# A change to a kernel

A Trainium2 kernel in Tile for eight cores. Each change is traced through the code before it is run; then its result is given, and at the end why.

## The inputs

From the reference program:

~~~python
D_MODEL = 1024
BATCH = 1
SEQ = 1024
DEPTH = 1
D_MIX = D_MODEL
MLA_HEADS = 4
MLA_NOPE = 128
MLA_ROPE = 64
MLA_QK = MLA_NOPE + MLA_ROPE
MLA_V = 128
MLA_Q_LORA = 384
MLA_KV_LORA = 256
DIFF_HEADS = 4
DIFF_DQK = 64
DIFF_DV = 2 * DIFF_DQK
IN_MLA = MLA_Q_LORA + MLA_KV_LORA + MLA_ROPE
IN_DIFF_Q = DIFF_HEADS * 2 * DIFF_DQK
IN_DIFF_V = DIFF_HEADS * DIFF_DV
IN_COLS = IN_MLA + 2 * IN_DIFF_Q + IN_DIFF_V
ROPE_THETA = 10000.0
Q_BLOCK = 128
RMS_EPS = 1e-6
PEER_HEADS = 8
PEER_NKEYS = 128
PEER_EXPERTS = PEER_NKEYS * PEER_NKEYS
PEER_DK_HALF = 128
PEER_TOPK = 16
PEER_CHUNK = 128
ADA_INIT = 0.2
kernel_name = "hybrid_mla_diffattn_peer_adaln"
_drawn_inputs = setup_float32
def setup_float32(seed: int = 0) -> dict:
    key = jax.random.key(0)
    keys = iter(jax.random.split(key, 40))
    def nrm(shape, scale):
        return jax.random.normal(next(keys), shape, jnp.float32) * scale
    def gain(shape):
        return 1.0 + nrm(shape, 0.02)
    L = DEPTH
    return {
        'x': nrm((BATCH, SEQ, D_MODEL), 1.0),
        'c': nrm((BATCH, D_MODEL), 1.0),
        'ada_w': nrm((L, D_MODEL, 6 * D_MODEL), ADA_INIT * D_MODEL ** -0.5),
        'ada_b': nrm((L, 6 * D_MODEL), 0.02),
        'norm1_g': gain((L, D_MODEL)),
        'w_in': nrm((L, D_MODEL, IN_COLS), D_MODEL ** -0.5),
        'mla_q_lat_g': gain((L, MLA_Q_LORA)),
        'mla_w_q_up': nrm((L, MLA_Q_LORA, MLA_HEADS * MLA_QK), MLA_Q_LORA ** -0.5),
        'mla_kv_lat_g': gain((L, MLA_KV_LORA)),
        'mla_w_kv_up': nrm((L, MLA_KV_LORA, MLA_HEADS * (MLA_NOPE + MLA_V)), MLA_KV_LORA ** -0.5),
        'mla_q_g': gain((L, MLA_QK)),
        'mla_k_g': gain((L, MLA_QK)),
        'diff_q_g': gain((L, DIFF_DQK)),
        'diff_k_g': gain((L, DIFF_DQK)),
        'diff_lq1': nrm((L, DIFF_DQK), 0.1),
        'diff_lk1': nrm((L, DIFF_DQK), 0.1),
        'diff_lq2': nrm((L, DIFF_DQK), 0.1),
        'diff_lk2': nrm((L, DIFF_DQK), 0.1),
        'diff_subln_g': gain((L, DIFF_DV)),
        'w_out': nrm((L, D_MIX, D_MODEL), D_MIX ** -0.5),
        'norm2_g': gain((L, D_MODEL)),
        'peer_w_q': nrm((L, D_MODEL, PEER_HEADS * 2 * PEER_DK_HALF), D_MODEL ** -0.5),
        'peer_sub_keys': nrm((L, PEER_HEADS, 2, PEER_NKEYS, PEER_DK_HALF), PEER_DK_HALF ** -0.5),
        'peer_u': nrm((L, PEER_EXPERTS, D_MODEL), D_MODEL ** -0.5),
        'peer_v': nrm((L, PEER_EXPERTS, D_MODEL), PEER_HEADS ** -0.5),
    }
def setup_float32(seed=0):
    import zlib
    import numpy as np
    out = dict(_drawn_inputs(seed))
    spreads = {}
    factors = {'ada_b': 3.459,
     'norm1_g': 8.0,
     'mla_q_lat_g': 8.0,
     'mla_w_q_up': 6.224,
     'mla_kv_lat_g': 8.0,
     'mla_w_kv_up': 3.774,
     'mla_q_g': 8.0,
     'mla_k_g': 8.0,
     'diff_q_g': 8.0,
     'diff_k_g': 8.0,
     'diff_lq1': 64.0,
     'diff_lk1': 8.0,
     'diff_lq2': 8.0,
     'diff_lk2': 4.58,
     'diff_subln_g': 59.139,
     'norm2_g': 8.0,
     'peer_u': 2.927}
    for name, (base, spread) in spreads.items():
        noise = np.random.default_rng([zlib.crc32(name.encode()), seed]).standard_normal(out[name].shape)
        drawn = base * np.exp(spread * noise) if base else spread * noise
        out[name] = __import__('jax').numpy.asarray(drawn.astype(out[name].dtype))
    for name, factor in factors.items():
        out[name] = (out[name] * factor).astype(out[name].dtype)
    return out
def setup_inputs():
    return {k: jnp.asarray(v).astype(jnp.bfloat16) for k, v in setup_float32(0).items()}
~~~

## The kernel

This version passes the check below. Parts that the changes do not touch are left out, as marked.

~~~python
import math
import numpy as np
from concourse import mybir
import concourse.bass as bass
from concourse.masks import make_identity
F32 = mybir.dt.float32
BF = mybir.dt.bfloat16
FH = mybir.dt.float16
I32 = mybir.dt.int32
U32 = mybir.dt.uint32
ALU = mybir.AluOpType
AF = mybir.ActivationFunctionType
AX = mybir.AxisListType
ET = mybir.EngineType
G = [list(range(8))]
ALLC = ("core_a", "core_b", "hbm")
EPS = 1e-6
NP_ = 8
def input_shard_spec():
    return {
        "ada_w": (None, None, ALLC),
        "ada_b": (None, ALLC),
    }
def rope_np():
    half = 32
    inv = 1.0 / (np.float32(10000.0) ** (np.arange(half, dtype=np.float32) / np.float32(half)))
    ang = np.arange(1024, dtype=np.float32)[:, None] * inv[None, :].astype(np.float32)
    return np.ascontiguousarray(np.concatenate([np.cos(ang), np.sin(ang)], axis=1).astype(np.float32))
def flag_np():
    f = np.zeros((8, 128, 4), np.float32)
    f[0:4, :, 0] = 1.0
    f[0:4, :, 2:4] = 1.0
    f[4:8, 0:64, 0] = 1.0
    f[4:8, :, 1] = 1.0
    f[4:8, 64:128, 3] = 1.0
    return np.ascontiguousarray(f.reshape(1024, 4))
def kernel(tc, ins, outs):
    nc = tc.nc
    V, S, PO, PE, SY = nc.vector, nc.scalar, nc.gpsimd, nc.tensor, nc.sync
    DI = mybir.DependencyInfo
    SYNC = DI(mybir.DependencyClass.Sync, mybir.DependencyReason.DATA)
    NOSYNC = DI(mybir.DependencyClass.NoSync, mybir.DependencyReason.DATA)
    def after(bi, other, how=SYNC):
        tc.add_manual_dep(bi.ins, other.ins.name, how, reason="order")
    chain = []
    depth = [2]
    def bulk(out, in_):
        bi = SY.dma_start(out=out, in_=in_)
        if len(chain) >= depth[0]:
            after(bi, chain[-depth[0]])
        chain.append(bi)
    def exchange(dst, src, stream=None, **kw):
        with tc.collective(replica_groups=G, shared_outs=[dst], sems=1, stream=stream) as cc:
            inc = cc.remote_dma_broadcast_einops(dst, src, remote_sem=cc.sems[0], **kw)
            cc.wait_inc(cc.sems[0], inc, acquire=[dst])
    rope_d = nc.inline_tensor(rope_np(), name="rope_tab")
    flag_d = nc.inline_tensor(flag_np(), name="flag_tab")
    with tc.sbuf_pool(name="per", bufs=1) as per, tc.psum_pool(name="psum", bufs=1) as pp, \
            tc.tile_pool(name="dram", bufs=1, space=bass.MemoryType.DRAM) as dr:
        g2_d = dr.tile([1, 1024], F32, name="g2_d")
        def big(shape, dt=F32):
            return pp.tile(shape, dt, name="big", tag="big", bufs=2)
        def us(shape, dt=F32):
            return pp.tile(shape, dt, name="us", tag="us", bufs=2)
        def sm(shape, dt=F32):
            return pp.tile(shape, dt, name="sm", tag="sm", bufs=2)
        idF = per.tile([128, 128], F32, name="idF")
        idB = per.tile([128, 128], BF, name="idB")
        idH = per.tile([128, 128], FH, name="idH")
# ... lines 70 to 72 left out
        maskB = per.tile([128, 128], BF, name="maskB")
# ... lines 74 to 76 left out
        onesB = per.tile([128, 128], BF, name="onesB")
        V.memset(onesB[:], 1.0 / 1024.0)
        onesF = per.tile([128, 128], F32, name="onesF")
        V.memset(onesF[:], 1.0)
        iotaI = per.tile([128, 128], I32, name="iotaI")
        PO.iota(iotaI[:], [[1, 128]], base=0, channel_multiplier=0)
        iotaB = per.tile([128, 128], BF, name="iotaB")
        V.tensor_copy(iotaB[:], iotaI[:])
        eT = per.tile([128, 64], F32, name="eT")
        PO.memset(eT[:], math.e)
        x2T = per.tile([128, 8, 128], F32, name="x2T")
        h2T = per.tile([128, 2, 8, 64], FH, name="h2T")
        modall = per.tile([128, 8, 6], F32, name="modall")
        prm = per.tile([128, 38], F32, name="prm")
        epsT = per.tile([128, 1], F32, name="epsT")
        V.memset(epsT[:], EPS)
        wA = per.tile([128, 8, 2240], BF, name="wA", tag="A")
        skT = per.tile([128, 16, 128], BF, name="skT")
        h2x = [per.tile([128, 8, 512 - 256 * i], FH, name=f"h2x{i}") for i in range(2)]
        mu = tc.alloc_tile_pool(name="mu", bufs=1, side="left")
        uTs = [mu.tile([128, 8, 8, 128], BF, name=f"uT{i}", tag=f"uT{i}") for i in range(2)]
        mg = tc.alloc_tile_pool(name="mg", bufs=1, side="left")
        fr = tc.alloc_tile_pool(name="front", bufs=1, side="right")
        f1 = tc.alloc_tile_pool(name="front1", bufs=1, side="left")
        if True:
            SL = 5 * 128
            snd = f1.tile([128, 8, SL], FH, name="snd")
            crow = f1.tile([8, 128], BF, name="crow")
# ... lines 105 to 107 left out
            prow = f1.tile([16, 128], BF, name="prow")
            prow0 = f1.tile([14, 128], BF, name="prow0")
            S.dma_start(out=prow0[0:6, :], in_=ins["ada_b"][0].rearrange("(b p) -> b p", p=128))
            for h in range(3):
                a_ = mg.tile([128, 8, 256], BF, name="ada", tag="ust", bufs=8)
# ... lines 113 to 115 left out
            xt = f1.tile([128, 1024], BF, name="xt")
            xo = fr.tile([128, 1024], BF, name="xo")
# ... lines 118 to 120 left out
            rope = f1.tile([128, 64], F32, name="rope")
            PO.dma_start(out=rope[:], in_=rope_d[bass.ds(pid * 128, 128), :])
            flg = fr.tile([128, 8], F32, name="flg")
# ... lines 124 to 131 left out
            gq = f1.tile([128, 4, 64], BF, name="gq")
# ... lines 133 to 135 left out
            lq = f1.tile([128, 4, 64], BF, name="lq")
# ... lines 137 to 139 left out
            wqu = f1.tile([128, 3, 768], BF, name="wqu")
            wku = f1.tile([128, 2, 1024], BF, name="wku")
# ... lines 142 to 154 left out
            sk_rows = fr.tile([128, 16, 128], BF, name="sk_rows")
# ... lines 156 to 159 left out
            silu = f1.tile([128, 8], FH, name="silu")
# ... lines 161 to 169 left out
            ab = f1.tile([128, 14], F32, name="ab")
            V.tensor_copy(ab[:], ps0[:])
            modm = fr.tile([128, 6], F32, name="modm")
# ... lines 173 to 177 left out
            st = f1.tile([128, 64], F32, name="st")
            tt = f1.tile([128, 64], F32, name="tt")
            def f4(w, tag):
                return f1.tile([128, w], F32, name="f4", tag=tag, bufs=1)
            def rsqrt(y, x, t):
                S.activation(t, x, AF.Ln, bias=epsT[:])
                return S.activation(y, t, AF.Exp, scale=-0.5)
            def weave(a, b):
                for i in range(max(len(a), len(b))):
                    for l in (a, b):
                        if i < len(l):
                            l[i]()
            xh = f1.tile([128, 1024], FH, name="xh")
# ... lines 191 to 197 left out
            def heat(n, ps=us):
                warm = ps([128, 512])
                for i in range(n):
                    PE.matmul(warm[:], lhsT=idB[:], rhs=wv[:, 0:512], start=True, stop=True)
# ... lines 202 to 205 left out
            a1 = f1.tile([128, 8], F32, name="a1")
            V.scalar_tensor_tensor(out=a1[:], in0=sc1, scalar=1.0, in1=n1g, op0=ALU.add, op1=ALU.mult)
            hT = f1.tile([128, 8, 128], FH, name="hT")
# ... lines 209 to 215 left out
            lamt = f1.tile([128, 8], F32, name="lamt")
            jk = f1.tile([128, 704], BF, name="jk")
            nlam = f1.tile([128, 1], F32, name="nlam")
            a2 = fr.tile([128, 8], F32, name="a2")
            Cg = f1.tile([128, 4, 64], FH, name="Cg")
            Sg = f1.tile([128, 4, 64], FH, name="Sg")
            gs = f1.tile([128, 4, 64], F32, name="gs")
            qkg = f1.tile([128, 1], F32, name="qkg")
# ... lines 224 to 226 left out
            def params():
                ps = sm([128, 16], BF)
                PE.transpose(ps[:], prow[:], idB[0:16, 0:16])
                V.tensor_copy(prm[:, 14:30], ps[:])
            def tables():
                ops = [lambda i=i: V.tensor_scalar(out=gs[:, i, :], in0=gq[:, i, :], scalar1=scl[i], scalar2=None,
                                                   op0=ALU.mult) for i in range(4)]
                ops += [lambda: V.tensor_mul(Cg[:, :, 0:32], gs[:, :, 0:32], cosb),
                        lambda: V.tensor_mul(Cg[:, :, 32:64], gs[:, :, 32:64], cosb),
                        lambda: V.tensor_mul(Sg[:, :, 32:64], gs[:, :, 0:32], sinb),
                        lambda: V.scalar_tensor_tensor(out=Sg[:, :, 0:32], in0=gs[:, :, 32:64], scalar=-1.0, in1=sinb,
                                                       op0=ALU.mult, op1=ALU.mult),
                        lambda: V.scalar_tensor_tensor(out=qkg[:], in0=prm[:, 28:29], scalar=192.0 ** -0.5,
                                                       in1=prm[:, 29:30], op0=ALU.mult, op1=ALU.mult)]
                return ops
            def flags_a():
                for i in range(2):
                    V.scalar_tensor_tensor(out=jk[:, 0:64], in0=lq[:, 2 * i, :], scalar=1.0, in1=lq[:, 2 * i + 1, :],
                                           op0=ALU.mult, op1=ALU.mult, accum_out=lamt[:, i:i + 1])
                S.activation(lamt[:, 2:4], lamt[:, 0:2], AF.Exp)
                V.scalar_tensor_tensor(out=a2[:], in0=sc2, scalar=1.0, in1=n2g, op0=ALU.add, op1=ALU.mult)
                V.scalar_tensor_tensor(out=flg[:, 5:6], in0=prm[:, 27:28], scalar=0.8, in1=flg[:, 1:2], op0=ALU.mult,
                                       op1=ALU.mult)
            def flags_b():
                V.tensor_sub(lamt[:, 4:5], lamt[:, 2:3], lamt[:, 3:4])
                V.tensor_add(flg[:, 5:6], flg[:, 5:6], flg[:, 2:3])
                V.tensor_scalar(out=nlam[:], in0=lamt[:, 4:5], scalar1=-1.0, scalar2=-0.2, op0=ALU.mult, op1=ALU.add)
                V.tensor_mul(flg[:, 4:5], flg[:, 1:2], nlam[:])
            def proj(dst, lo, hi):
                for k in range(8):
                    PE.matmul(dst, lhsT=hT[:, k, :], rhs=wA[:, k, lo:hi], start=(k == 0), stop=(k == 7))
            ropeo = f1.tile([128, 5, 64], FH, name="ropeo")
            dqk = f1.tile([128, 16, 64], FH, name="dqk")
            pe = f1.tile([128, 5, 64], FH, name="pe")
            def do_rope(out, xin, n, ci, eng):
                tg = "rmv" if eng is V else "rm"
                m1 = f1.tile([128, 512], FH, name="rm", tag=tg, bufs=4)
                m2 = f1.tile([128, 512], FH, name="rm", tag=tg, bufs=4)
# ... lines 265 to 273 left out
            def diff_proj(w):
                pD = us([128, 512])
                proj(pD[:], 704 + 512 * w, 1216 + 512 * w)
                return pD
            sds = {}
            def diff_sq(w, pD):
                sd = f1.tile([128, 512], F32, name="sd", tag="sd", bufs=2)
                S.activation(sd[:], pD[:], AF.Square, scale=1.0 / 8.0)
                sds[w] = sd
            def diff_red(w):
                a = 20 + 8 * w
                V.tensor_reduce(out=st[:, a:a + 8], in_=sds[w][:].rearrange("p (h d) -> p h d", h=8), axis=AX.X, op=ALU.add)
            def diff_scale(w, pD):
                a = 48 + 8 * w
                xd = f1.tile([128, 512], FH, name="xd", tag="xd", bufs=2)
                xdv = xd[:].rearrange("p (h d) -> p h d", h=8)
                V.tensor_tensor(out=xdv, in0=pD[:].rearrange("p (h d) -> p h d", h=8),
                                in1=st[:, a:a + 8].unsqueeze(2).to_broadcast([128, 8, 64]), op=ALU.mult)
                return xdv
# ... lines 293 to 305 left out
            xT = fr.tile([128, 8, 128], BF, name="xT")
            skv_ = skT[:].rearrange("p s (a k) -> p k s a", k=16)
            ut = {}
            def load_u(i):
                bulk(ut[i][:], u_v[:, 2 * i:2 * i + 2, :])
            def fill_u(e, eng):
                t = ut[e // 2]
                pu = us([128, 8, 128], BF)
                for b in range(8):
                    PE.transpose(pu[:, b, :], t[:, e % 2, b * 128:(b + 1) * 128], idB[:])
                if eng is V:
                    V.tensor_copy(uTs[e // 8][:, :, e % 8, :], pu[:])
                else:
                    S.copy(uTs[e // 8][:, :, e % 8, :], pu[:])
            def fill_x():
                pxt = big([128, 8, 128], BF)
                for b in range(8):
                    PE.transpose(pxt[:, b, :], xo[:, b * 128:(b + 1) * 128], idB[:])
                S.copy(xT[:], pxt[:])
            def fill_sk(g_, eng):
                pk = us([128, 8, 128], BF)
                for b in range(8):
                    PE.transpose(pk[:, b, :], sk_rows[:, 8 * g_ + b, :], idB[:])
                (V.tensor_copy if eng is V else S.copy)(skv_[:, 8 * g_:8 * g_ + 8, :, :],
                                                        pk[:].rearrange("p k (s a) -> p k s a", s=16))
            for i in range(8):
                ut[i] = mg.tile([128, 2, 1024], BF, name="ust", tag="ust", bufs=8)
# ... lines 333 to 335 left out
            rcv = fr.tile([128, 8, SL], FH, name="rcv")
            if True:
# ... lines 338 to 349 left out
                lat = f1.tile([128, 640], FH, name="lat")
                latT = f1.tile([128, 5, 128], FH, name="latT")
# ... lines 352 to 393 left out
                qn = f1.tile([128, 4, 128], FH, name="qn")
                kn = f1.tile([128, 4, 128], FH, name="kn")
# ... lines 396 to 447 left out
        ga0 = [mg.tile([128, 4, 4, 8, 16], BF, name="ga", tag="ust", bufs=8) for _ in range(4)]
        ga1 = [mg.tile([128, 8, 2, 8, 16], BF, name="ga", tag="ust", bufs=8) for _ in range(2)]
        ring = [mg.tile([128, 2, 1024], BF, name="ring", tag="ust", bufs=8) for _ in range(2)]
        tk = tc.alloc_tile_pool(name="tk", bufs=1, side="left", reuse_waits="tile")
        at = tc.alloc_tile_pool(name="attn", bufs=1, side="right", reuse_waits="tile")
        if True:
            w_out = at.tile([128, 8, 1024], BF, name="w_out")
# ... lines 455 to 457 left out
            wq = per.tile([128, 8, 2048], BF, name="wq", tag="A")
# ... lines 459 to 461 left out
            q0m = at.tile([128, 8, 128], FH, name="q0m")
            q1m = at.tile([128, 8, 128], FH, name="q1m")
            def qmask(lo):
                eng = PO if lo else V
                for qm, rm_ in ((q0m, rowm), (q1m, row2)):
                    eng.tensor_scalar(out=qm[:, lo:lo + 4, :], in0=rcv[:, lo:lo + 4, 0:128], scalar1=rm_, scalar2=None,
                                      op0=ALU.mult)
            def bd(ap, w=64):
                return ap.unsqueeze(2).to_broadcast([128, 8, w])
            class Tile_:
                pass
            def S_(qi, ws=(0, 1), o_=None):
                nk = qi + 1
                n = nk * 128
                if o_ is None:
                    o_ = Tile_()
                    o_.qi, o_.n = qi, n
                    o_.sg = at.tile([128, 16], F32, name="sg", tag="sg", bufs=4)
# ... lines 480 to 501 left out
            def M_(o_, w=None):
                sa, n = o_.sg, o_.n
                if w is None:
                    V.tensor_reduce(out=sa[:, 0:2], in_=o_.bt[:, :, 0:n], axis=AX.X, op=ALU.max, negate=True)
                else:
                    V.tensor_reduce(out=sa[:, w:w + 1], in_=o_.St[w], axis=AX.X, op=ALU.max, negate=True)
            def E_(o_, ws=(0, 1)):
                if ws[0] == 0:
                    o_.P = at.tile([128, 2, 1024], BF, name="P", tag="P", bufs=2)
                for w in ws:
                    S.activation(o_.P[:, w, 0:o_.n], o_.St[w], AF.Exp, bias=o_.sg[:, w:w + 1],
                                 accum_out=o_.sg[:, 2 + w:3 + w])
            def D_(o_):
                sa = o_.sg
                V.reciprocal(sa[:, 4:6], sa[:, 2:4])
                V.scalar_tensor_tensor(out=sa[:, 6:7], in0=sa[:, 2:3], scalar=nlamh, in1=sa[:, 5:6],
                                       op0=ALU.mult, op1=ALU.mult)
                o_.dg = at.tile([128, 128], BF, name="dg", tag="dg", bufs=2)
                V.tensor_scalar(out=o_.dg[:], in0=idB[:], scalar1=sa[:, 6:7], scalar2=None, op0=ALU.mult)
            def PT_(o_):
                nk = o_.qi + 1
                o_.PT = at.tile([128, 8, 128], BF, name="PT", tag="PT", bufs=2)
                for c0 in range(0, nk, 4):
                    c1 = min(c0 + 4, nk)
                    pt = sm([128, 4, 128])
                    for kb in range(c0, c1):
                        PE.matmul(pt[:, kb - c0, :], lhsT=o_.P[:, 0, kb * 128:(kb + 1) * 128], rhs=idB[:],
                                  start=True, stop=False)
                        PE.matmul(pt[:, kb - c0, :], lhsT=o_.P[:, 1, kb * 128:(kb + 1) * 128], rhs=o_.dg[:],
                                  start=False, stop=True)
                    S.copy(o_.PT[:, c0:c1, :], pt[:, 0:c1 - c0, :])
            def V_(oa, ob_, ps=sm):
                po = ps([128, 2, 128])
                pr = at.tile([128, 8], F32, name="pr", tag="pr", bufs=2)
                of = at.tile([128, 2, 128], F32, name="of", tag="of", bufs=2)
# ... lines 537 to 543 left out
                jo = at.tile([128, 2, 128], BF, name="ob", tag="ob", bufs=2)
# ... lines 545 to 548 left out
            def N_(vr):
                pr = vr[0]
                rsqrt(pr[:, 2:4], pr[:, 0:2], pr[:, 6:8])
            def R1_(vr):
                pr, of, q0 = vr
                V.tensor_scalar(out=pr[:, 4:6], in0=pr[:, 2:4], scalar1=fdiff, scalar2=fmla, op0=ALU.mult, op1=ALU.add)
                ob = at.tile([128, 2, 128], BF, name="ob", tag="ob", bufs=2)
                V.tensor_tensor(out=ob[:], in0=of[:], in1=pr[:, 4:6].unsqueeze(2).to_broadcast([128, 2, 128]),
                                op=ALU.mult)
                return ob, q0
            def R2_(obr, snd2):
                ob, q0 = obr
                pot = sm([128, 2, 128], BF)
                for i in range(2):
                    PE.transpose(pot[:, 1 - i, :], ob[:, i, :], idB[:])
                a = 2 * (q0 % 4)
                return V.tensor_scalar(out=snd2[:, a:a + 4, :].rearrange("p s t -> p (s t)"),
                                in0=pot[:].rearrange("p s t -> p (s t)"), scalar1=gcol, scalar2=None, op0=ALU.mult)
            def mix(snd2):
                mixT = at.tile([128, 8, 64], BF, name="mixT", tag="mixT", bufs=1)
                exchange(mixT[:], snd2[:], rearrange="R p S f -> S p R f")
                return mixT
            rs = {}
            def res1(h, mixT):
                x2v = x2T[:, :, 64 * h:64 * h + 64]
                t1 = rs["t1"] = at.tile([128, 8, 64], F32, name="t1", tag="t1")
                sqb = rs["sqb"] = at.tile([128, 8, 64], BF, name="sqb", tag="sqb")
# ... lines 576 to 586 left out
            def res2(h):
# ... lines 588 to 592 left out
                nw = at.tile([128, 3, 64], F32, name="nw", tag="nw")
                rsqrt(nw[:, 1, :], pss[:], nw[:, 0, :])
                t2 = at.tile([128, 8, 64], F32, name="t2", tag="t2")
# ... lines 596 to 599 left out
                else:
                    hs = at.tile([128, 8, 32], FH, name="hs")
# ... lines 602 to 604 left out
                return hb
            def u_tile(hf, e, fn):
                h2v = h2x[hf][:].rearrange("p r (b t) -> p r b t", b=8)
                pu = us([128, 512])
                for k in range(8):
                    PE.matmul(pu[:], lhsT=uTs[e // 8][:, k, e % 8, :], rhs=h2v[:, :, k, :], start=(k == 0), stop=(k == 7))
                src = pu[:].rearrange("q (r p t) -> q r p t", r=8, p=4)
                S.activation(ga0[e // 4][:, e % 4].rearrange("q p r t -> q r p t"), src, fn)
            def u_pair(i):
                h2v = h2x[1][:].rearrange("p r (b t) -> p r b t", b=8)
                pu = us([128, 2, 256])
                for e in range(2):
                    for k in range(8):
                        PE.matmul(pu[:, e, :], lhsT=uTs[i // 4][:, k, (2 * i + e) % 8, :], rhs=h2v[:, :, k, :], start=(k == 0), stop=(k == 7))
                for e in range(2):
                    S.activation(ga1[i // 4][:, (2 * i + e) % 8].rearrange("q p r t -> q r p t"),
                                 pu[:, e, :].rearrange("q (r p t) -> q r p t", r=8, p=2), AF.Gelu)
            def gelu_fix(i):
                gv = ga0[i][:].rearrange("q e p r t -> q (e p r t)")
                S.activation(gv, gv, AF.Gelu)
            lTs = []
            keys = {}
            def tkA(h):
                qT = tk.tile([128, 16, 64], FH, name="qT", tag="qT", bufs=1)
                pq = big([128, 16, 64])
                for hp in range(16):
                    for k in range(8):
                        PE.matmul(pq[:, hp, :], lhsT=wq[:, k, hp * 128:(hp + 1) * 128], rhs=h2T[:, h, k, :],
                                  start=(k == 0), stop=(k == 7))
                S.copy(qT[:], pq[:])
                keys[h] = qT
            def tkB(h):
                qT = keys[h]
                v16 = tk.tile([128, 8, 16], F32, name="v16", tag="v16")
# ... lines 639 to 644 left out
                key = tk.tile([128, 8, 128], F32, name="key", tag="x2k")
# ... lines 646 to 648 left out
                for j in range(0, 8, 2):
                    yield
                    kt = tk.tile([128, 2, 128], F32, name="kt", tag="kt")
# ... lines 652 to 659 left out
                ii = tk.tile([128, 4, 2, 16], I32, name="ii", tag="ii")
# ... lines 661 to 664 left out
                cand = tk.tile([128, 4, 50], F32, name="cand", tag="cand")
                eid = tk.tile([128, 4, 50], I32, name="eid", tag="eid")
# ... lines 667 to 679 left out
                mx = tk.tile([128, 4], F32, name="mx", tag="mx")
                V.tensor_scalar(out=mx[:], in0=cand[:, :, 0], scalar1=2.0 ** -6, scalar2=None, op0=ALU.add)
                pk_ = tk.tile([128, 4, 50], F32, name="pk_", tag="pk_")
# ... lines 683 to 687 left out
                pick = tk.tile([128, 4, 16], F32, name="pick", tag="pick")
                kt = tk.tile([128, 4, 50], F32, name="kt2", tag="kt")
# ... lines 690 to 696 left out
                if h == 1:
                    eidx = tk.tile([128, 64], I32, name="eidx")
                    V.tensor_scalar(out=eidx[:], in0=pki, scalar1=16383, scalar2=None, op0=ALU.bitwise_and)
                    idx = tk.tile([128, 32], I32, name="idx")
# ... lines 701 to 705 left out
                tmpi = tk.tile([128, 3, 64], I32, name="tmpi", tag="tmpi")
# ... lines 707 to 710 left out
                lst = tk.tile([128, 3, 64], F32, name="lst", tag="eid")
                V.tensor_copy(lst[:, 0:2, :], tmpi[:, 0:2, :])
                keys[h] = (tmpi, lst)
            def tkB2(h, eng):
                tmpi, lst = keys[h]
                pex = tk.tile([128, 4, 16], F32, name="pex", tag="pex")
# ... lines 717 to 722 left out
                zz = tk.tile([128, 8], F32, name="zz", tag="zz")
                if h == 1:
                    den = tk.tile([128, 4, 16], F32, name="den", tag="cand")
# ... lines 726 to 733 left out
                if h == 1:
                    gk = keys["gk"] = tk.tile([128, 32], F32, name="gk")
# ... lines 736 to 739 left out
            def tkC(h):
                lst = keys[h]
                plt = sm([128, 3, 64])
                for i in range(3):
                    for hh in range(2):
                        r_ = slice(64 * hh, 64 * hh + 64)
                        PE.transpose(plt[r_, i, :], lst[r_, i, :], idF[r_, r_])
                lT = tk.tile([128, 3, 64], BF, name="lT", tag="lT", bufs=2)
                V.tensor_copy(lT[:], plt[:])
                lTs.append(lT)
            def run(g, n=1):
                for _ in range(n):
                    next(g, None)
            ID, GE = AF.Identity, AF.Gelu
            with tc.manual_schedule(engines={ET.PE, ET.DVE, ET.Activation}):
                snA = at.tile([128, 8, 64], BF, name="snd2", tag="snd2", bufs=2)
                snB = at.tile([128, 8, 64], BF, name="snd2", tag="snd2", bufs=2)
# ... lines 757 to 884 left out
        if True:
            bk = tc.alloc_tile_pool(name="back", bufs=1, side="right", reuse_waits="tile")
            Grs = []
            cur = {}
            iotaT = bk.tile([128, 128, 8], BF, name="iotaT")
            PO.tensor_copy(iotaT[:], iotaB[:].unsqueeze(2).to_broadcast([128, 128, 8]))
            def row(h, g, i):
                return lTs[h][:, i:i + 1, 8 * g:8 * g + 8].to_broadcast([128, 128, 8])
            def gE(h, g):
                Ah = bk.tile([128, 128, 8], BF, name="Ah", tag="Ah", bufs=2)
                Bh = bk.tile([128, 128, 8], BF, name="Bh", tag="Bh", bufs=2)
                V.tensor_tensor(out=Ah[:], in0=iotaT[:], in1=row(h, g, 0), op=ALU.is_equal)
                V.tensor_tensor(out=Bh[:], in0=iotaT[:], in1=row(h, g, 1), op=ALU.is_equal)
                cur[h, g] = Ah, Bh
            def gM(h, g):
                Ah = cur[h, g][0]
                V.tensor_tensor(out=Ah[:], in0=Ah[:], in1=row(h, g, 2), op=ALU.mult)
            def gD(h, g):
                gE(h, g)
                gM(h, g)
            def gP(h, g):
                if g % 2 == 0:
                    cur["Gs"] = bk.tile([128, 8, 16, 16], BF, name="Gs", tag="Gs", bufs=2)
                Gs = cur["Gs"]
                Gsv = Gs[:].rearrange("p s i t -> p t (s i)")
                Ah, Bh = cur.pop((h, g))
                for c in range(2):
                    pg = sm([128, 4, 128])
                    for q in range(4):
                        PE.matmul(pg[:, q, :], lhsT=Bh[:, :, 4 * c + q], rhs=Ah[:, :, 4 * c + q], start=True, stop=True)
                    o = 8 * (g % 2) + 4 * c
                    S.copy(Gsv[:, o:o + 4, :], pg[:])
                if g % 2 == 1:
                    Gr = bk.tile([128, 8, 256], BF, name="Gr", tag="Gr", bufs=4)
                    exchange(Gr[:], Gs[:].rearrange("p s i t -> p s (i t)"), stream="g", rearrange="R p S f -> S p R f")
                    Grs.append(Gr)
            RING = 6
            acc = bk.tile([128, 32], F32, name="acc")
            hrow = bk.tile([128, 1024], FH, name="hrow")
            ugs = {}
            dk = [0]
            h4 = bk.tile([128, 8, 128], FH, name="h4", tag="pd", bufs=3)
            PO.tensor_copy(h4[:].rearrange("p b (c t) -> p b c t", c=4),
                           h2T[:, 1, :, 32:64].unsqueeze(2).to_broadcast([128, 8, 4, 32]))
            def mk_hrow():
                ph = big([128, 8, 128])
                for b in range(8):
                    PE.matmul(ph[:, b, :], lhsT=h4[:, b, :], rhs=idH[:],
                              start=True, stop=True)
                S.copy(hrow[:], ph[:].rearrange("p b d -> p (b d)"))
            def gath(k):
                ug = ugs[k] = bk.tile([128, 1024], BF, name="ug", tag="ug", bufs=RING)
                PO.indirect_dma_start(ug[:], None, ins["peer_u"][0],
                                      bass.IndirectOffsetOnAxis(ap=keys["idx"][:, k:k + 1].bitcast(U32), axis=0))
            def dots(n):
                for _ in range(n):
                    k = dk[0]
                    if k == 32:
                        return
                    pd = bk.tile([128, 1024], BF, name="pd", tag="pd", bufs=3)
                    if k % 6 == 5:
                        V.scalar_tensor_tensor(out=pd[:], in0=ugs.pop(k)[:], scalar=1.0, in1=hrow[:], op0=ALU.mult,
                                               op1=ALU.mult, accum_out=acc[:, k:k + 1])
                    else:
                        V.tensor_tensor(out=pd[:], in0=ugs.pop(k)[:], in1=hrow[:], op=ALU.mult)
                        S.activation(pd[:], pd[:], AF.Copy, accum_out=acc[:, k:k + 1])
                    if k + RING < 32:
                        gath(k + RING)
                    dk[0] += 1
            m32 = bk.tile([128, 32], BF, name="m32")
# ... lines 955 to 957 left out
            def coefs():
                gl = bk.tile([128, 32], F32, name="gl")
                cf = bk.tile([128, 32], BF, name="cf")
                S.activation(gl[:], acc[:], AF.Gelu)
                V.tensor_tensor(out=cf[:], in0=keys["gk"][:], in1=gl[:], op=ALU.mult)
                dg = keys["dg"] = bk.tile([128, 32, 32], BF, name="dg", tag="pd", bufs=3)
                V.tensor_tensor(out=dg[:], in0=m32[:].unsqueeze(1).to_broadcast([128, 32, 32]),
                                in1=cf[:].unsqueeze(2).to_broadcast([128, 32, 32]), op=ALU.mult)
            vgs = {}
            VRING = 12
            def vslot(k):
                k = k % VRING
                return ring[k // 2][:, k % 2, :] if k < 4 else vgs[0][:, k - 4, :]
            nv = [0]
            ck = [0]
            def vgath(n):
                for _ in range(n):
                    k = nv[0]
                    if k == 32 or k >= ck[0] + VRING:
                        return
                    if k == 4:
                        vgs[0] = mu.tile([128, VRING - 4, 1024], BF, name="vg", tag="uT1")
                    PO.indirect_dma_start(vslot(k), None, ins["peer_v"][0],
                                          bass.IndirectOffsetOnAxis(ap=keys["idx"][:, k:k + 1].bitcast(U32), axis=0))
                    nv[0] += 1
            def sv(n):
                if ck[0] == 0:
                    keys["pq"] = sm([128, 256])
                for _ in range(n):
                    k = ck[0]
                    for j in range(4):
                        PE.matmul(keys["pq"][32 * j:32 * j + 32, :], lhsT=keys["dg"][:, k, :],
                                  rhs=vslot(k)[:, 256 * j:256 * j + 256], start=(k == 0), stop=(k == 31))
                    ck[0] += 1
            g2q = bk.tile([128, 256], F32, name="g2q")
            for j in range(4):
                SY.dma_start(out=g2q[32 * j:32 * j + 32, :],
                             in_=g2_d[0:1, 256 * j:256 * j + 256].to_broadcast([32, 256]))
            def load_x2q():
                x2q = keys["x2q"] = bk.tile([128, 256], F32, name="x2q")
                for j in range(4):
                    S.dma_start(out=x2q[32 * j:32 * j + 32, :], in_=cur["x2k"][96:128, 256 * j:256 * j + 256])
            def sfin():
                pq, x2q = keys["pq"], keys["x2q"]
                yq = bk.tile([128, 512], F32, name="yq", tag="pd", bufs=3)[:, 0:256]
                yb = bk.tile([128, 1024], BF, name="yb", tag="ys", bufs=2)[:, 0:256]
                oq = bk.tile([128, 8, 256], BF, name="oq", tag="Gr", bufs=4)
                V.tensor_tensor(out=yq, in0=pq[:], in1=g2q[:], op=ALU.mult)
                V.tensor_tensor(out=yb, in0=yq, in1=x2q[:], op=ALU.add)
                exchange(oq[:], yb, stream="g", repeat="R p f -> S p R f")
                oqv = outs[0][0][512:1024, :].rearrange("(r u t) (j f) -> u j t r f", r=8, u=2, j=4)
                for j in range(4):
                    (SY if j % 2 else S).dma_start(out=oqv[1, j], in_=oq[32 * j:32 * j + 32, :, :])
            g2b = bk.tile([128, 8, 128], F32, name="g2b")
            g2f = g2b[:].rearrange("p b d -> p (b d)")
            SY.dma_start(out=g2f, in_=g2_d[0:1, :].to_broadcast([128, 1024]))
            def prep_x2():
                x2p = big([128, 8, 128])
                for b in range(8):
                    PE.transpose(x2p[:, b, :], x2T[:, b, :], idF[:])
                x2k = cur["x2k"] = tk.tile([128, 1024], F32, name="x2k", tag="x2k")
                S.copy(x2k[:], x2p[:].rearrange("p b d -> p (b d)"))
            vS_ = []
            def load_v():
                vS = per.tile([128, 16, 1024], BF, name="vS", tag="A")
                v_v = ins["peer_v"][0, bass.ds(spid * 2048, 2048), :].rearrange("(n p) d -> p n d", p=128)
                for i in range(8):
                    bulk(vS[:, 2 * i:2 * i + 2, :], v_v[:, 2 * i:2 * i + 2, :])
                vS_.append(vS)
            vt = {}
            out_v = outs[0][0].rearrange("(h r p q) d -> h p q r d", h=2, r=8, p=4)
            def vpre(p):
                Gv = Grs[p][:].rearrange("p r (e t) -> p e r t", e=16)
                for i, g_ in enumerate(ga1 if p > 3 else ga0):
                    n = 8 if p > 3 else 4
                    gap = g_[:, :, p % 4, :, :]
                    V.tensor_tensor(out=gap, in0=gap, in1=Gv[:, n * i:n * i + n, :, :], op=ALU.mult)
                py = [big([128, 512]), us([128, 512])]
                ys = bk.tile([128, 1024], BF, name="ys", tag="ys", bufs=2)
                vt[p] = [py, ys]
            def vmm(p, hf, e0, e1):
                py = vt[p][0]
                for e in range(e0, e1):
                    ga = ga1[e // 8][:, e % 8, p - 4] if p > 3 else ga0[e // 4][:, e % 4, p]
                    PE.matmul(py[hf][:], lhsT=ga,
                              rhs=vS_[0][:, e, hf * 512:(hf + 1) * 512], start=(e == 0), stop=(e == 15))
            def vys(p, hf):
                py, ys = vt[p][:2]
                V.tensor_tensor(out=ys[:, hf * 512:(hf + 1) * 512], in0=py[hf][:],
                                in1=g2f[:, hf * 512:(hf + 1) * 512], op=ALU.mult)
            def vrs(p, c0, wid):
                if c0 == 0:
                    yr = bk.tile([16, 1024], BF, name="yr", tag="yr", bufs=3)
                    vt[p].append(yr)
                ys, yr = vt[p][1:3]
                ysv, yrv = ys[:, c0:c0 + wid], yr[:, c0:c0 + wid]
                with tc.collective(replica_groups=G, shared_outs=[yrv], shared_ins=[ysv], sems=1, stream=f"rs{(p + c0 // 512) % 2}") as cc:
                    inc = cc.remote_dma_broadcast_einops(yrv, ysv, remote_sem=cc.sems[0],
                                                         reduce="R (S q) f -> S q f", op=ALU.add)
                    cc.wait_inc(cc.sems[0], inc, acquire=[yrv], acquire_for_writing=[ysv])
            def vfin(p, c0, wid):
                yr = vt[p][2]
                yrv = yr[:, c0:c0 + wid]
                if c0 == 0 and p == 0:
                    cur["oa"] = mu.tile([64, 8192], BF, name="oa", tag="uT0")
                oa = cur["oa"][32 * (p % 2):32 * (p % 2) + 16, :]
                for c in range(c0, c0 + wid, 512):
                    x2r = bk.tile([16, 512], F32, name="x2r", tag="ug", bufs=RING)
                    S.dma_start(out=x2r[:], in_=cur["x2k"][16 * p:16 * p + 16, c:c + 512])
                    V.tensor_add(yr[:, c:c + 512], yr[:, c:c + 512], x2r[:])
                oav = oa[:, 8 * c0:8 * c0 + 8 * wid].rearrange("q (r f) -> q r f", r=8)
                exchange(oav, yrv, stream=f"ag{(p + c0 // 512) % 2}", repeat="R p f -> S p R f")
                SY.dma_start(out=out_v[p // 4, p % 4][:, :, c0:c0 + wid], in_=oav)
            with tc.manual_schedule(engines={ET.PE, ET.DVE, ET.Activation, ET.Pool}):
                gD(0, 0)
                tkA(1)
                load_v()
                gD(0, 1)
                u_tile(0, 12, GE)
                gB = tkB(1)
# ... lines 1078 to 1117 left out
                run(gX)
                gP(0, 7)
                vpre(1)
                run(gX)
                dots(1)
                fin = {(3, 0): (0,), (3, 1): (1,), (4, 0): (2,), (4, 1): (3,), (5, 1): (4,)}
                def seq(*fs):
                    def f():
                        for a in fs:
                            a[0](*a[1:])
                    return f
                todo = {(0, 0, 1): seq((tkC, 1)), (1, 0, 0): seq((gD, 1, 0)), (1, 1, 0): seq((gP, 1, 0)),
                        (1, 1, 1): seq((gD, 1, 1)), (2, 0, 1): seq((gP, 1, 1)),
                        (2, 1, 3): seq((prep_x2,), (load_x2q,)), (3, 0, 1): seq((coefs,)),
                        (3, 0, 2): seq((gD, 1, 2)), (3, 1, 0): seq((gD, 1, 3)), (3, 1, 1): seq((gP, 1, 2)),
                        (3, 1, 3): seq((gP, 1, 3))}
                pre = {(1, 0, 2): 2, (2, 0, 2): 3, (3, 0, 3): 4, (4, 1, 1): 5}
                for p in range(6):
                    for hf in range(2):
                        for q in range(4):
                            vmm(p, hf, 4 * q, 4 * q + 4)
                            dots(1)
                            if dk[0] > 31 - RING:
                                vgath(2)
                            if (p, hf, q) > (3, 0, 3):
                                sv(1)
                            if (p, hf, q) in todo:
                                todo[p, hf, q]()
                            if (p, hf, q) in pre:
                                vpre(pre[p, hf, q])
                        vys(p, hf)
                        if p == 5:
                            vrs(p, 512 * hf, 512)
                        for f_ in fin.get((p, hf), ()):
                            vfin(f_, 0, 1024)
                    if p < 5:
                        vrs(p, 0, 1024)
                sv(32 - ck[0])
                vfin(5, 0, 512)
                sfin()
                vfin(5, 512, 512)
        bk.release()
        tk.release()
        mg.release()
        mu.release()
~~~

## The check

Each version is built for the chip and then run in the instruction-level simulator with its race detector on. The run must end, and the outputs must be finite and agree with the reference within bounds. A version can fail by a data race, a semaphore race, a deadlock, NaN or inf, wrong values, a read of memory that it has not written, or a refusal by the build. The simulator fills memory that was never written with NaN and refuses most reads of bytes that still belong to an earlier tile. Tile gives a tile its slot at its first write; tiles of one tag take their slots in the order in which the code first writes them, while other ready work may be reordered; a deadlock over slots is found when the kernel is built. The race detector takes semaphore waits and drains, with what follows from them, as order. Queue order serves between TensorE's matmuls and transposes, except in the row-tile case below; on another engine it does not order a compute instruction's write after an earlier compute instruction's read, whatever the distance. It also counts as data races, when nothing orders them, two engines on one PSUM bank and 32-partition quadrant, reads included; two matmuls from different row tiles of one tiling mode into one bank and quadrant; and two Pool instructions in which different Q7 cores both read or both write the same 16 partitions, the cores being counted from each operand's start partition. A wait on an engine's compute instruction covers its earlier compute instructions. Most reads of SBUF or PSUM bytes last written under another tensor's name are refused, padding included.

## Change 1, to the kernel above

~~~diff
--- before.py
+++ after.py
@@ -744,9 +744,11 @@
                     for hh in range(2):
                         r_ = slice(64 * hh, 64 * hh + 64)
                         PE.transpose(plt[r_, i, :], lst[r_, i, :], idF[r_, r_])
-                lT = tk.tile([128, 3, 64], BF, name="lT", tag="lT", bufs=2)
-                V.tensor_copy(lT[:], plt[:])
-                lTs.append(lT)
+                lT = tk.tile([128, 64], BF, name="lT", tag="lT", bufs=2)
+                lF = tk.tile([128, 3, 64], F32, name="lF", tag="lF", bufs=2)
+                V.tensor_copy(lT[:], plt[:, 1, :])
+                V.tensor_copy(lF[:], plt[:])
+                lTs.append((lT, lF))
             def run(g, n=1):
                 for _ in range(n):
                     next(g, None)
@@ -888,20 +890,16 @@
             cur = {}
             iotaT = bk.tile([128, 128, 8], BF, name="iotaT")
             PO.tensor_copy(iotaT[:], iotaB[:].unsqueeze(2).to_broadcast([128, 128, 8]))
-            def row(h, g, i):
-                return lTs[h][:, i:i + 1, 8 * g:8 * g + 8].to_broadcast([128, 128, 8])
-            def gE(h, g):
-                Ah = bk.tile([128, 128, 8], BF, name="Ah", tag="Ah", bufs=2)
+            def gD(h, g):
+                Ah = bk.tile([128, 8, 128], BF, name="Ah", tag="Ah", bufs=2)
                 Bh = bk.tile([128, 128, 8], BF, name="Bh", tag="Bh", bufs=2)
-                V.tensor_tensor(out=Ah[:], in0=iotaT[:], in1=row(h, g, 0), op=ALU.is_equal)
-                V.tensor_tensor(out=Bh[:], in0=iotaT[:], in1=row(h, g, 1), op=ALU.is_equal)
+                lT, lF = lTs[h]
+                for t in range(8):
+                    V.tensor_scalar(out=Ah[:, t, :], in0=iotaB[:], scalar1=lF[:, 0, 8 * g + t:8 * g + t + 1],
+                                    scalar2=lF[:, 2, 8 * g + t:8 * g + t + 1], op0=ALU.is_equal, op1=ALU.mult)
+                V.tensor_tensor(out=Bh[:], in0=iotaT[:], in1=lT[:].unsqueeze(1)[:, :, 8 * g:8 * g + 8].to_broadcast([128, 128, 8]),
+                                op=ALU.is_equal)
                 cur[h, g] = Ah, Bh
-            def gM(h, g):
-                Ah = cur[h, g][0]
-                V.tensor_tensor(out=Ah[:], in0=Ah[:], in1=row(h, g, 2), op=ALU.mult)
-            def gD(h, g):
-                gE(h, g)
-                gM(h, g)
             def gP(h, g):
                 if g % 2 == 0:
                     cur["Gs"] = bk.tile([128, 8, 16, 16], BF, name="Gs", tag="Gs", bufs=2)
@@ -911,11 +909,11 @@
                 for c in range(2):
                     pg = sm([128, 4, 128])
                     for q in range(4):
-                        PE.matmul(pg[:, q, :], lhsT=Bh[:, :, 4 * c + q], rhs=Ah[:, :, 4 * c + q], start=True, stop=True)
+                        PE.matmul(pg[:, q, :], lhsT=Bh[:, :, 4 * c + q], rhs=Ah[:, 4 * c + q, :], start=True, stop=True)
                     o = 8 * (g % 2) + 4 * c
                     S.copy(Gsv[:, o:o + 4, :], pg[:])
                 if g % 2 == 1:
-                    Gr = bk.tile([128, 8, 256], BF, name="Gr", tag="Gr", bufs=4)
+                    Gr = bk.tile([128, 8, 256], BF, name="Gr", tag="Gr", bufs=3)
                     exchange(Gr[:], Gs[:].rearrange("p s i t -> p s (i t)"), stream="g", rearrange="R p S f -> S p R f")
                     Grs.append(Gr)
             RING = 6
@@ -950,6 +948,8 @@
                         S.activation(pd[:], pd[:], AF.Copy, accum_out=acc[:, k:k + 1])
                     if k + RING < 32:
                         gath(k + RING)
+                    if k % 3 == 2 and (k < 12 or k > 15):
+                        vgath(1)
                     dk[0] += 1
             m32 = bk.tile([128, 32], BF, name="m32")
             V.tensor_copy(m32[0:32, :], idB[0:32, 0:32])
@@ -964,10 +964,12 @@
                 V.tensor_tensor(out=dg[:], in0=m32[:].unsqueeze(1).to_broadcast([128, 32, 32]),
                                 in1=cf[:].unsqueeze(2).to_broadcast([128, 32, 32]), op=ALU.mult)
             vgs = {}
-            VRING = 12
+            VRING = 16
             def vslot(k):
                 k = k % VRING
-                return ring[k // 2][:, k % 2, :] if k < 4 else vgs[0][:, k - 4, :]
+                if k < 4:
+                    return ring[k // 2][:, k % 2, :]
+                return vgs[0][:, k - 4, :] if k < 12 else vgs[k][:]
             nv = [0]
             ck = [0]
             def vgath(n):
@@ -975,8 +977,10 @@
                     k = nv[0]
                     if k == 32 or k >= ck[0] + VRING:
                         return
+                    if 12 <= k < 16:
+                        vgs[k] = bk.tile([128, 1024], BF, name="ug", tag="ug", bufs=RING)
                     if k == 4:
-                        vgs[0] = mu.tile([128, VRING - 4, 1024], BF, name="vg", tag="uT1")
+                        vgs[0] = mu.tile([128, 8, 1024], BF, name="vg", tag="uT1")
                     PO.indirect_dma_start(vslot(k), None, ins["peer_v"][0],
                                           bass.IndirectOffsetOnAxis(ap=keys["idx"][:, k:k + 1].bitcast(U32), axis=0))
                     nv[0] += 1
@@ -994,16 +998,16 @@
                 SY.dma_start(out=g2q[32 * j:32 * j + 32, :],
                              in_=g2_d[0:1, 256 * j:256 * j + 256].to_broadcast([32, 256]))
             def load_x2q():
-                x2q = keys["x2q"] = bk.tile([128, 256], F32, name="x2q")
+                x2q = keys["x2q"] = bk.tile([128, 1024], F32, name="x2q", tag="Gs", bufs=2)[:, 0:256]
                 for j in range(4):
-                    S.dma_start(out=x2q[32 * j:32 * j + 32, :], in_=cur["x2k"][96:128, 256 * j:256 * j + 256])
+                    SY.dma_start(out=x2q[32 * j:32 * j + 32, :], in_=cur["x2k"][96:128, 256 * j:256 * j + 256])
             def sfin():
                 pq, x2q = keys["pq"], keys["x2q"]
                 yq = bk.tile([128, 512], F32, name="yq", tag="pd", bufs=3)[:, 0:256]
                 yb = bk.tile([128, 1024], BF, name="yb", tag="ys", bufs=2)[:, 0:256]
-                oq = bk.tile([128, 8, 256], BF, name="oq", tag="Gr", bufs=4)
+                oq = bk.tile([128, 8, 256], BF, name="oq", tag="Gr", bufs=3)
                 V.tensor_tensor(out=yq, in0=pq[:], in1=g2q[:], op=ALU.mult)
-                V.tensor_tensor(out=yb, in0=yq, in1=x2q[:], op=ALU.add)
+                V.tensor_tensor(out=yb, in0=yq, in1=x2q, op=ALU.add)
                 exchange(oq[:], yb, stream="g", repeat="R p f -> S p R f")
                 oqv = outs[0][0][512:1024, :].rearrange("(r u t) (j f) -> u j t r f", r=8, u=2, j=4)
                 for j in range(4):
@@ -1055,19 +1059,23 @@
                     inc = cc.remote_dma_broadcast_einops(yrv, ysv, remote_sem=cc.sems[0],
                                                          reduce="R (S q) f -> S q f", op=ALU.add)
                     cc.wait_inc(cc.sems[0], inc, acquire=[yrv], acquire_for_writing=[ysv])
-            def vfin(p, c0, wid):
+            def vadd(p, c0, wid):
                 yr = vt[p][2]
-                yrv = yr[:, c0:c0 + wid]
+                for c in range(c0, c0 + wid, 512):
+                    x2r = bk.tile([16, 512], F32, name="x2r", tag="x2r", bufs=2)
+                    S.dma_start(out=x2r[:], in_=cur["x2k"][16 * p:16 * p + 16, c:c + 512])
+                    V.tensor_add(yr[:, c:c + 512], yr[:, c:c + 512], x2r[:])
+            def vag(p, c0, wid):
+                yrv = vt[p][2][:, c0:c0 + wid]
                 if c0 == 0 and p == 0:
                     cur["oa"] = mu.tile([64, 8192], BF, name="oa", tag="uT0")
                 oa = cur["oa"][32 * (p % 2):32 * (p % 2) + 16, :]
-                for c in range(c0, c0 + wid, 512):
-                    x2r = bk.tile([16, 512], F32, name="x2r", tag="ug", bufs=RING)
-                    S.dma_start(out=x2r[:], in_=cur["x2k"][16 * p:16 * p + 16, c:c + 512])
-                    V.tensor_add(yr[:, c:c + 512], yr[:, c:c + 512], x2r[:])
                 oav = oa[:, 8 * c0:8 * c0 + 8 * wid].rearrange("q (r f) -> q r f", r=8)
                 exchange(oav, yrv, stream=f"ag{(p + c0 // 512) % 2}", repeat="R p f -> S p R f")
                 SY.dma_start(out=out_v[p // 4, p % 4][:, :, c0:c0 + wid], in_=oav)
+            def vfin(p, c0, wid):
+                vadd(p, c0, wid)
+                vag(p, c0, wid)
             with tc.manual_schedule(engines={ET.PE, ET.DVE, ET.Activation, ET.Pool}):
                 gD(0, 0)
                 tkA(1)
@@ -1120,7 +1128,6 @@
                 vpre(1)
                 run(gX)
                 dots(1)
-                fin = {(3, 0): (0,), (3, 1): (1,), (4, 0): (2,), (4, 1): (3,), (5, 1): (4,)}
                 def seq(*fs):
                     def f():
                         for a in fs:
@@ -1128,19 +1135,25 @@
                     return f
                 todo = {(0, 0, 1): seq((tkC, 1)), (1, 0, 0): seq((gD, 1, 0)), (1, 1, 0): seq((gP, 1, 0)),
                         (1, 1, 1): seq((gD, 1, 1)), (2, 0, 1): seq((gP, 1, 1)),
-                        (2, 1, 3): seq((prep_x2,), (load_x2q,)), (3, 0, 1): seq((coefs,)),
+                        (3, 0, 1): seq((coefs,), (prep_x2,)),
                         (3, 0, 2): seq((gD, 1, 2)), (3, 1, 0): seq((gD, 1, 3)), (3, 1, 1): seq((gP, 1, 2)),
-                        (3, 1, 3): seq((gP, 1, 3))}
+                        (3, 1, 2): seq((vadd, 0, 0, 1024)), (3, 1, 3): seq((gP, 1, 3), (load_x2q,), (vag, 0, 0, 1024)),
+                        (4, 0, 1): seq((vadd, 1, 0, 1024)), (4, 0, 2): seq((vag, 1, 0, 1024)),
+                        (4, 1, 0): seq((vadd, 2, 0, 1024)), (4, 1, 2): seq((vag, 2, 0, 1024)),
+                        (5, 0, 0): seq((vadd, 3, 0, 1024)), (5, 0, 2): seq((vag, 3, 0, 1024)),
+                        (5, 1, 1): seq((vadd, 4, 0, 1024)), (5, 1, 2): seq((vag, 4, 0, 1024))}
                 pre = {(1, 0, 2): 2, (2, 0, 2): 3, (3, 0, 3): 4, (4, 1, 1): 5}
                 for p in range(6):
                     for hf in range(2):
                         for q in range(4):
                             vmm(p, hf, 4 * q, 4 * q + 4)
                             dots(1)
-                            if dk[0] > 31 - RING:
+                            if dk[0] == 32:
                                 vgath(2)
                             if (p, hf, q) > (3, 0, 3):
                                 sv(1)
+                            if p and (hf, q) == (0, 0):
+                                vrs(p - 1, 0, 1024)
                             if (p, hf, q) in todo:
                                 todo[p, hf, q]()
                             if (p, hf, q) in pre:
@@ -1148,11 +1161,9 @@
                         vys(p, hf)
                         if p == 5:
                             vrs(p, 512 * hf, 512)
-                        for f_ in fin.get((p, hf), ()):
-                            vfin(f_, 0, 1024)
-                    if p < 5:
-                        vrs(p, 0, 1024)
-                sv(32 - ck[0])
+                while ck[0] < 32:
+                    sv(1)
+                    vgath(2)
                 vfin(5, 0, 512)
                 sfin()
                 vfin(5, 512, 512)
~~~

### Trace

1. The hunks, in order.
- tkC: `lT` becomes `[128, 64]` BF (list 1); new `lF` `[128, 3, 64]` F32, tag lF, two slots; `lTs` holds a pair.
- gD: `row`, `gE`, `gM` go; `Ah` is `[128, 8, 128]`, filled by eight `V.tensor_scalar`; `Bh` keeps one `tensor_tensor`.
- gP: `rhs=Ah[:, 4 * c + q, :]`; tag Gr drops from 4 slots to 3, also in `sfin`.
- dots: `vgath(1)` at some `k`. `VRING` goes from 12 to 16; v slots 12 to 15 are ug tiles.
- load_x2q: `x2q` moves to tag Gs, and its DMAs to the SY queue.
- vfin splits into `vadd` and `vag`; `x2r` gets its own tag of two slots.
- Main loop: `vrs(p-1)` moves past the first matmuls of p; `prep_x2`, `load_x2q` and the final parts move in `todo`; the tail alternates `sv(1)` and `vgath(2)`.

2. Is the new Ah the same matrix? Before, `Ah[p, a, t] = (a == l0[p, 8g+t]) * l2`. Now `Ah[p, t, a] = (iotaB[a] == lF[p,0,8g+t]) * lF[p,2,8g+t]`. Both scalars are `[128, 1]` F32 of one dtype, which is what the Trainium skill's VectorE page asks of two pointer scalars. in0, output and scalars are SBUF tiles from partition 0. The matmul reads `Ah[:, 4c+q, :]`, 128 columns, so the product is unchanged. The weight formerly rounded to BF in `lT`; now the F32 weight rounds on the write to `Ah`, the same single rounding. For t = 0, 3, 7 at g = 7 the columns are 56, 59, 63, inside 64. All eight t write all of `Ah` before the matmuls.

3. Does Bh still get list 1? `V.tensor_copy(lT[:], plt[:, 1, :])` takes it, and `lT[:].unsqueeze(1)[:, :, 8*g:8*g+8]` is `[128, 1, 8]`, broadcast to `[128, 128, 8]`. `lF` is written whole by `V.tensor_copy(lF[:], plt[:])`. Two halves (`h` = 0 and 1), two slots each: nothing is recycled. Printed uses of `gE` and `gM` were only inside `gD`; unseen calls are not guessed at.

4. Space. tk: lT goes from 2 x 384 to 2 x 128, minus 512; lF adds 2 x 768 = 1536; net +1024 bytes. bk: Gr minus 4096, x2q minus 1024, x2r plus 2 x 2048 = 4096; net -1024. In the back phase the sum is unchanged. In the attention phase tk is 1 KiB larger beside `at`, whose total cannot be formed from the printed lines; the growth is small.

5. Do three Gr slots suffice? Seven tiles: Gr0 to Gr5, then `oq`. Gr3 is made by `gP(0, 7)` and needs Gr0's slot, last read by `vpre(0)`. From `gP(0, 7)` to the loop every line is printed, and only `vpre(1)` stands there, while `vmm(0,…)` needs `vt[0]`; hence `vpre(0)` precedes `gP(0, 7)`. Gr4 at (2,0,1) needs `vpre(1)`, before the loop. Gr5 at (3,1,3) needs `vpre(2)` at (1,0,2). `oq` needs `vpre(3)` at (2,0,2). Every release is earlier in code, so the tag cannot lock.

6. Run the v ring. Calls in dots fall at k = 2, 5, 8, 11, 17, 20, 23, 26, 29: nine calls, v rows 0 to 8. k = 14 is excluded. Row 4, at dots 17, first writes `vg` in tag uT1 (8 x 1024 x 2 = 16384 bytes, equal to uT1). The old code wrote it only from dk = 26. Do readers of `uTs[1]` come later? The printed loop has no `u_tile` or `u_pair`. `coefs` at trip 25 needs 32 dots, so at least 6 stand before the loop; the exact count lies in the omitted lines. With 6, dots 17 is at trip 11, after every u matmul.

7. Could rows 12 to 15 steal ug slots from pending gathers? They follow row 8, and beyond nine only the `dk[0] == 32` branch issues. By then all 32 `gath` calls and all their readers are emitted, so ug tiles 32 to 35 take slots of tiles read earlier. `x2r` has left the tag, so those four may stay to the end.

8. The ring at sv. With 6 earlier dots: trip 25 leaves nv = 11, trip 26 13, trip 27 15, trip 28 16 (stopped by `k >= ck[0] + VRING`), then `sv(1)` consumes row 0. Trip 29 issues row 16 into `ring[0]` half 0, read by the earlier sv. Row 28 maps to `vgs[12]`, whose reader sv(12) is already emitted. Trips 28 to 47 give ck = 20 and nv = 32; the tail runs 12 more. Each row is gathered before its matmul, and start and stop still fall on 0 and 31. More earlier dots only fill the ring sooner.

9. Are early gathers supplied with indices? `gath` for the same dots reads `keys["idx"]` already. `ring` is in tag ust: ga0 4 + ga1 2 + ring 2 = 8 slots, so writing ring earlier cannot starve ga1.

10. x2q in tag Gs: 1024 x 4 = 4096 bytes, equal to Gs (8 x 16 x 16 x 2). It is the seventh tile, first written at (3,1,3) after `gP(1, 3)`, and needs the fifth Gs's slot, whose exchange ran in `gP(1, 1)` at (2,0,1). Four DMAs of 32 partitions write all 256 columns that `sfin` reads. Source `x2k` is made at (3,0,1), earlier; its tag partner `key` belongs to tkB, whose runs precede the loop as far as printed.

11. prep_x2 at (3,0,1) takes a `big` slot. py[3][0] is open; py[2][0] was read by `vys(2, 0)`, so its slot is free. py[4][0] first writes at (4,0,0), after `S.copy` frees x2p. Two slots suffice.

12. yr has three slots. yr0 first writes at (1,0,0), yr1 at (2,0,0), yr2 at (3,0,0). yr3 at (4,0,0) needs `vag(0)` at (3,1,3). yr4 at (5,0,0) needs `vag(1)` at (4,0,2). yr5 after (5,0,3) needs `vag(2)` at (4,1,2). All precede. ys: `vys(p, 0)` needs `vrs(p-2)`, at (p-1,0,0); `yb` needs ys4, sent at (5,0,0).

13. vadd: each `x2r` DMA waits for the adds two tiles back, which lie earlier in DVE order. `vadd(0)` at (3,1,2) follows `prep_x2` and `vrs(0)`; every `vag(p)` follows its `vadd(p)`. `oa` is allocated in `vag(0)`, the first vag, and rows alternate 0 and 32 as before. p = 5 still goes through `vfin`.

14. Weighing: no wait points to a later instruction, no new operand is illegal, and the arithmetic is the same. The riskiest access is the earlier write of `vg` over `uT1`; the loop's lack of any u matmul closes it with few earlier dots. What remains is the unseen part and the 1 KiB of tk. The forecast is a pass.

Verdict before the run: it passes the check (chance of passing: 81 in 100).

### Result

The version passed the check.

## Why change 1 passed

A near version was refused by the build:

~~~text
ValueError: Not enough space for pool "back" with 74.375 kb per partition, max_allocated=0 in MemoryType.SB. There was 69.5625 kb per partition left
Pool allocated at kernel.py:974
~~~

From that version to this one:

~~~diff
--- before.py
+++ after.py
@@ -914,5 +914,5 @@
                     S.copy(Gsv[:, o:o + 4, :], pg[:])
                 if g % 2 == 1:
-                    Gr = bk.tile([128, 8, 256], BF, name="Gr", tag="Gr", bufs=4)
+                    Gr = bk.tile([128, 8, 256], BF, name="Gr", tag="Gr", bufs=3)
                     exchange(Gr[:], Gs[:].rearrange("p s i t -> p s (i t)"), stream="g", rearrange="R p S f -> S p R f")
                     Grs.append(Gr)
@@ -999,5 +999,5 @@
                              in_=g2_d[0:1, 256 * j:256 * j + 256].to_broadcast([32, 256]))
             def load_x2q():
-                x2q = keys["x2q"] = bk.tile([128, 256], F32, name="x2q")
+                x2q = keys["x2q"] = bk.tile([128, 1024], F32, name="x2q", tag="Gs", bufs=2)[:, 0:256]
                 for j in range(4):
                     SY.dma_start(out=x2q[32 * j:32 * j + 32, :], in_=cur["x2k"][96:128, 256 * j:256 * j + 256])
@@ -1006,7 +1006,7 @@
                 yq = bk.tile([128, 512], F32, name="yq", tag="pd", bufs=3)[:, 0:256]
                 yb = bk.tile([128, 1024], BF, name="yb", tag="ys", bufs=2)[:, 0:256]
-                oq = bk.tile([128, 8, 256], BF, name="oq", tag="Gr", bufs=4)
+                oq = bk.tile([128, 8, 256], BF, name="oq", tag="Gr", bufs=3)
                 V.tensor_tensor(out=yq, in0=pq[:], in1=g2q[:], op=ALU.mult)
-                V.tensor_tensor(out=yb, in0=yq, in1=x2q[:], op=ALU.add)
+                V.tensor_tensor(out=yb, in0=yq, in1=x2q, op=ALU.add)
                 exchange(oq[:], yb, stream="g", repeat="R p f -> S p R f")
                 oqv = outs[0][0][512:1024, :].rearrange("(r u t) (j f) -> u j t r f", r=8, u=2, j=4)
@@ -1136,7 +1136,7 @@
                 todo = {(0, 0, 1): seq((tkC, 1)), (1, 0, 0): seq((gD, 1, 0)), (1, 1, 0): seq((gP, 1, 0)),
                         (1, 1, 1): seq((gD, 1, 1)), (2, 0, 1): seq((gP, 1, 1)),
-                        (3, 0, 1): seq((coefs,), (prep_x2,), (load_x2q,)),
+                        (3, 0, 1): seq((coefs,), (prep_x2,)),
                         (3, 0, 2): seq((gD, 1, 2)), (3, 1, 0): seq((gD, 1, 3)), (3, 1, 1): seq((gP, 1, 2)),
-                        (3, 1, 2): seq((vadd, 0, 0, 1024)), (3, 1, 3): seq((gP, 1, 3), (vag, 0, 0, 1024)),
+                        (3, 1, 2): seq((vadd, 0, 0, 1024)), (3, 1, 3): seq((gP, 1, 3), (load_x2q,), (vag, 0, 0, 1024)),
                         (4, 0, 1): seq((vadd, 1, 0, 1024)), (4, 0, 2): seq((vag, 1, 0, 1024)),
                         (4, 1, 0): seq((vadd, 2, 0, 1024)), (4, 1, 2): seq((vag, 2, 0, 1024)),
~~~

The place where the near version ran out of space is the `back` pool. The near version kept `Gr` at `bufs=4` and gave `x2q` a buffer of its own; the build refused 74.375 KiB where 69.5625 KiB was left, 4.8125 KiB too much. The message decides the rule: a pool's whole demand must fit the space left.

Cutting `bufs=4` to `bufs=3` removes one 4096-byte slot, and placing `x2q` in `tag="Gs"`, whose slots are already 4096 bytes, removes 1024. That is 5 KiB, so 69.375 KiB, about 0.1875 KiB under the limit if the rest is equal.

The savings must not lock the tags. Three Gr slots serve seven tiles because each earlier reader is emitted first: Gr3 in `gP(0, 7)` follows `vpre(0)`, as step 5 inferred, Gr4 at (2,0,1) follows `vpre(1)`, Gr5 at (3,1,3) follows `vpre(2)`, and `oq` follows `vpre(3)`. `load_x2q` now follows `gP(1, 3)`, so `x2q` takes the slot of the fifth Gs, whose exchange was issued in `gP(1, 1)`. The `x2k` it reads is made at (3,0,1).

The simulator pass does not settle anything about the chip.

The trace in hindsight. The forecast was right. Step 4 decided it: tk plus 1024 and bk minus 1024, net zero; steps 5 and 10 showed that the shared tags do not lock. Step 6 is false in "The old code wrote it only from dk = 26": in the printed loop rows 0 and 1 go out at dk 26, rows 2 and 3 at 27, and `vg` is first written with row 4 at dk 28. Step 14 called the `vg` write the riskiest access and left the 1 KiB of tk as a remainder; the near run shows that space was a narrow margin. The result settles step 4's open doubt about the attention phase. Steps 6 and 8 rested on the number of dots in left-out lines, and step 5 inferred that `vpre(0)` came before `gP(0, 7)`. Step 12's "sent" is loose: `vrs` uses `reduce=`, so each core reads its peers' `ys`, and a core's own `ys` may be rewritten only once its peers' reads of it are counted; the order of the code that step 12 gives stands.

To carry over. When a change adds slots to one tag and takes them from another, add up the pool in bytes, then check for each cut or shared tag that the last reader of the reused slot is emitted before the new tile's first write.
